# A change to a kernel

A Trainium2 kernel in raw Bass. Each change is traced through the code before it is run; then its result is given, and at the end why.

## The inputs

From the reference program:

~~~python
D_MODEL = 1024
BATCH = 1
SEQ = 256
DEPTH = 1
MIX_WIDTH = D_MODEL
MLA_WIDTH = MIX_WIDTH // 2
RET_WIDTH = MIX_WIDTH - MLA_WIDTH
MLA_HEADS = 4
MLA_NOPE_DIM = 128
MLA_ROPE_DIM = 64
MLA_QK_DIM = MLA_NOPE_DIM + MLA_ROPE_DIM
MLA_V_DIM = MLA_WIDTH // MLA_HEADS
MLA_Q_RANK = 256
MLA_KV_RANK = 128
Q_BLOCK = 128
RET_HEADS = 4
RET_HEAD_DIM = RET_WIDTH // RET_HEADS
RET_CHUNK = 128
MEM_TOKENS = 256
CROSS_HEADS = 4
CROSS_HEAD_DIM = D_MODEL // CROSS_HEADS
N_GROUPS = 4
EXPERTS_PER_GROUP = 8
N_EXPERTS = N_GROUPS * EXPERTS_PER_GROUP
TOP_K = 2
EXPERT_FF = 256
ROPE_BASE = 10000.0
EPS = 1e-6
NEG_INF = -1e30
IN_SPLITS = (MLA_Q_RANK, MLA_KV_RANK, MLA_ROPE_DIM, RET_WIDTH, RET_WIDTH, RET_WIDTH, RET_WIDTH)
IN_COLS = sum(IN_SPLITS)
DEPTH_2 = 2
HEAD_DIM = 64
FOX_HEADS = 8
FOX_WIDTH = FOX_HEADS * HEAD_DIM
POOL_GROUPS = 4
POOL_WINDOWS = (2, 4, 8, 16)
POOL_WIDTH = D_MODEL - FOX_WIDTH
POOL_GROUP_DIM = POOL_WIDTH // POOL_GROUPS
RWKV_HEADS = D_MODEL // HEAD_DIM
def setup_inputs(seed=0):
    out = dict(first_inputs(seed))
    for name, value in second_inputs(seed + 1).items():
        if name != "x":
            out[name + "_2"] = value
    return out
def setup_inputs(seed=0):
    import zlib
    import numpy as np
    out = dict(_drawn_inputs(seed))
    spreads = {}
    factors = {'mla_q_norm_g': 7.082,
     'mla_kv_norm_g': 8.0,
     'mla_q_qk_g': 8.0,
     'mla_k_qk_g': 8.0,
     'ret_gn_g': 13.815,
     'cross_norm_g': 8.0,
     'mem_norm_g': 4.01,
     'cross_q_qk_g': 4.271,
     'cross_k_qk_g': 4.673,
     'hy_f_bias_2': 21.808,
     'hy_q_gain_2': 118.944,
     'hy_k_gain_2': 123.4,
     'rw_k_k_2': 200.0,
     'rw_ln_b_2': 200.0,
     'moe_norm_g': 8.0,
     'router_b_group': 8.0,
     'router_b_expert': 8.0,
     'ffn_norm_2': 3.246,
     'hy_pool_scale_2': 33.063,
     'rw_w0_2': 3.654,
     'rw_w1_2': 8.0,
     'rw_w2_2': 8.0,
     'rw_a0_2': 2.776,
     'rw_a1_2': 3.354,
     'rw_a2_2': 3.321,
     'rw_k_a_2': 20.662,
     'rw_r_k_2': 2.979,
     'rw_ln_w_2': 44.842}
    for name, (base, spread) in spreads.items():
        noise = np.random.default_rng([zlib.crc32(name.encode()), seed]).standard_normal(out[name].shape)
        drawn = base * np.exp(spread * noise) if base else spread * noise
        out[name] = __import__('jax').numpy.asarray(drawn.astype(out[name].dtype))
    for name, factor in factors.items():
        out[name] = (out[name] * factor).astype(out[name].dtype)
    return out
~~~

## The kernel

This version passes the check below. Parts that the changes do not touch are left out, as marked.

~~~python
import itertools
from contextlib import ExitStack
import numpy as np
import concourse.bass as bass
from concourse import mybir
F32 = mybir.dt.float32
R32 = mybir.dt.float32r
I32 = mybir.dt.int32
ALU = mybir.AluOpType
ACT = mybir.ActivationFunctionType
AX = mybir.AxisListType
P = 128
S = 256
T = S // P
D = 1024
KD = D // P
EPS = 1e-6
NEG = -1e30
QR, KVR, RD, RW = 256, 128, 64, 512
H, ND, VD = 4, 128, 128
QK = ND + RD
IN1 = QR + KVR + RD + 4 * RW
G, EPG, FF = 4, 8, 256
FH, HD, FW = 8, 64, 512
# ... lines 25 to 47 left out
    half = 64
# ... lines 49 to 91 left out
    out, at = [], 0
# ... lines 93 to 107 left out
def build(nc, out, phases="ABCDEFGO", **A):
    ctx = ExitStack()
    with ctx:
# ... lines 111 to 123 left out
        def sem(name):
            if name not in sems:
                sems[name] = ctx.enter_context(nc.semaphore(name))
            return sems[name]
# ... lines 128 to 136 left out
        full = {r: sem(f"full_{r}") for r in RINGS}
        moved = {r: sem(f"moved_{r}") for r in RINGS}
# ... lines 139 to 141 left out
        def fill(pe, ring, name):
            n, size = filled[ring], len(RINGS[ring])
            filled[ring] += 1
            jobs[name] = (ring, n)
            if n >= size:
                pe.wait_ge(moved[ring], n - size + 1)
            return RINGS[ring][n % size]
        def take(eng, ring, name):
            n = taken[ring]
            assert jobs[name] == (ring, n), (name, jobs[name], ring, n)
            taken[ring] += 1
            eng.wait_ge(full[ring], n + 1)
            return RINGS[ring][n % len(RINGS[ring])]
        def peek(eng, name):
            ring, n = jobs[name]
            eng.wait_ge(full[ring], n + 1)
            return RINGS[ring][n % len(RINGS[ring])]
        def await_moved(eng, *names):
            need = {}
            for name in names:
                ring, n = jobs[name]
                need[ring] = max(need.get(ring, 0), n + 1)
            for ring, n in need.items():
                eng.wait_ge(moved[ring], n)
# ... lines 166 to 169 left out
        SLOT, SLOTS, MORE = 2048, 8, 5
# ... lines 171 to 179 left out
        def slot_view(slots, parts, kt, cols, as_rounded=False):
# ... lines 181 to 195 left out
        fence = {}
        def unit(name, src, kt, cols, parts=P, slot=None, pieces=None):
# ... lines 198 to 205 left out
        def weights(pe, name, last_job=None):
            n = unit_at[name]
            _, _, slots, value = units[n]
            pe.wait_ge(arrived[slots[0]], value)
            if last_job is not None:
                released[n] = last_job
            return unit_view(name)
        def stream(sp, names):
            for name in names:
# ... lines 215 to 224 left out
                if slots[0] >= SLOTS or name.startswith("f1"):
                    for job in fence.get(name.split(".")[0], ()):
                        ring, k = jobs[job if job in jobs else "cols"]
                        sp.wait_ge(full[ring], k + 1)
                for src, dst in pieces:
                    sp.dma_start(unit_view(name) if dst is None else dst, src).then_inc(arrived[slots[0]], 16)
        def linear_units(name, w, n_cols, k=D):
            kt = k // P
            for c in range(0, n_cols, 512):
                w_ = min(512, n_cols - c)
                step = max(1, min(kt, SLOT // w_))
# ... lines 236 to 256 stand in the diff
                n[0] += 1
# ... lines 258 to 260 left out
        X = sb("X", [P, T, D])
# ... lines 262 to 265 left out
        stat = sb("stat", [P, 256])
# ... lines 267 to 269 left out
        EXTRA = 12288
        work = sb_both("work", WORK)
# ... lines 272 to 274 left out
        ident = C("ident")
        def col(name, n, i=0):
            return cols[:, COL[name] + i:COL[name] + i + n]
        def view(at, *shape, as_rounded=False):
            n = int(np.prod(shape))
            assert at + n <= WORK, (at, n)
            v = rounded("work", at, n) if as_rounded else work[:, at:at + n]
            if len(shape) == 2:
                v = v.rearrange("p (a b) -> p a b", a=shape[0])
            elif len(shape) == 3:
                v = v.rearrange("p (a b c) -> p a b c", a=shape[0], b=shape[1])
            elif len(shape) == 4:
                v = v.rearrange("p (a b c d) -> p a b c d", a=shape[0], b=shape[1], c=shape[2])
            return v
        def view_r(at, *shape):
            return view(at, *shape, as_rounded=True)
        def bc(ap, n, axis):
            v = ap.unsqueeze(axis)
            shape = list(v.shape)
            shape[axis] = n
            return v.to_broadcast(shape)
        hT = view(0, KD, S)
        mixT = view(2048, KD, S)
        xn = view(4096, T, D)
        sq = xn
# ... lines 300 to 305 stand in the diff
                    ready(t)
                nc.scalar.activation(sq[:, t], src[:, t], ACT.Square,
                                     accum_out=stat[:, dst_stat + t:dst_stat + t + 1]).then_inc(sem(f"ss_{u}"), 1)
                act.wait_ge(sem(f"rstd_{u}"), t + 1)
                to, x_ = xn[:, t], src[:, t]
# ... lines 311 to 314 left out
        def rsqrt(pool, dst, src, n, mul, eps, done):
            links["pool"](nc.gpsimd.tensor_scalar(dst, src, mul, eps, ALU.mult, ALU.add))
            nc.gpsimd.tensor_tensor(dst, dst, neghalf[:, 0:n], ALU.pow).then_inc(done, 1)
# ... lines 318 to 322 left out
        def norm_pe(pe, u, xn=xn, tiles=range(T), ring="D"):
            for t in tiles:
                pe.wait_ge(sem(f"xn_{u}"), t + 1)
                for half in range(2):
                    ps = fill(pe, ring, f"hT_{u}.{t}.{half}")
                    for k in range(4):
                        kk = half * 4 + k
                        mm = nc.tensor.transpose(ps[:, k * P:(k + 1) * P], xn[:, t, kk * P:(kk + 1) * P], ident)
                    mm.then_inc(full[ring], 1)
        def norm_dve(dve, u, gain, hT=hT, gi=0, tiles=range(T), gains=None):
            for t in tiles:
                for half in range(2):
                    ps = take(dve, "D", f"hT_{u}.{t}.{half}")
                    nc.vector.tensor_tensor(hT[:, half * 4:half * 4 + 4, t * P:(t + 1) * P],
                                            ps[:, :].rearrange("p (k n) -> p k n", k=4),
                                            bc(col(gain, 4, gi + half * 4) if gains is None else gains[:, half * 4:half * 4 + 4],
# ... lines 339 to 351 stand in the diff
                                           rowsmall[:, 416:420], rowsmall[:, 420:428])
        gain_c = cols[:, P + 2:P + 2 + KD]
        def row_dma(eng, name, r):
            src = A[name]
# ... lines 356 to 390 left out
            nc.tensor.transpose(ps[:, 0:NROWS], rows_in[0:NROWS, :], ident[0:NROWS, 0:NROWS]).then_inc(full["D"], 1)
        def start_dve(dve):
            ps = take(dve, "D", "cols")
            nc.vector.tensor_copy(cols[:, 0:NROWS], ps[:, 0:NROWS]).then_inc(moved["D"], 1)
# ... lines 395 to 421 left out
        def rope(eng, ve, link, x, n, half, t, scratch, step, done=None):
# ... lines 423 to 448 left out
        O = dict(cq=0, ckv=QR, kpe=QR + KVR, rq=448, rk=960, rv=1472, rg=1984)
# ... lines 450 to 452 left out
        memkv = view(22400, T, 2 * D)
# ... lines 454 to 461 left out
        def mixA_pe(pe):
# ... lines 463 to 560 left out
            for t in range(T):
                pe.wait_ge(sem("ro_gated"), t + 1)
                ps = fill(pe, "D", f"roT.{t}")
# ... lines 564 to 571 stand in the diff
                           ps[:, 0:dst.shape[1] * dst.shape[2]].rearrange("p (a b) -> p a b", a=dst.shape[1])
                           ).then_inc(moved["A"], 1)
        def copy_chunk_dve(dve, name, dst):
            ps = take(dve, "D", name)
            nc.vector.tensor_copy(dst, ps[:, 0:dst.shape[1]] if len(dst.shape) == 2 else
                                  ps[:, 0:dst.shape[1] * dst.shape[2]].rearrange("p (a b) -> p a b", a=dst.shape[1])
                                  ).then_inc(moved["D"], 1)
        def mixA_act(act):
# ... lines 580 to 596 left out
            for c, w_ in ((0, 512), (1, 256)):
                ps = take(act, "A", f"uq.{c}.0")
                nc.scalar.copy(qk[:, 0, 0].rearrange("p h d -> p (h d)")[:, c * 512:c * 512 + w_], ps[:, 0:w_]).then_inc(moved["A"], 1)
            for c in range(2):
# ... lines 601 to 603 left out
                nc.scalar.copy(val[:, 0, 2 * c:2 * c + 2], v[:, :, ND:]).then_inc(moved["A"], 1)
            def kv_act(chunks):
                for c in chunks if "B" in phases else ():
# ... lines 607 to 612 stand in the diff
                    nc.scalar.copy(dst[0:n, j, 0:2], ps[0:n, :].rearrange("p (a b) -> p a b", a=2)).then_inc(moved["A"], 1)
            act.wait_ge(sem("nmax"), 1)
            for h in range(H):
                for t, (lo, hi) in enumerate(((0, P), (P, 3 * P))):
                    nc.scalar.activation(sc[:, h, lo:hi], sc[:, h, lo:hi], ACT.Exp, bias=stat[:, 40 + 4 * t + h:41 + 4 * t + h],
                                         accum_out=stat[:, 48 + 4 * t + h:49 + 4 * t + h]).then_inc(sem("exp"), 1)
# ... lines 619 to 628 left out
        def mixA_pool(pool):
# ... lines 630 to 633 left out
            links["pool"](nc.gpsimd.tensor_scalar(stat[:, 20:22], stat[:, 16:18], 1.0 / QR, EPS, ALU.mult, ALU.add))
            links["pool"](nc.gpsimd.tensor_scalar(stat[:, 22:24], stat[:, 18:20], 1.0 / KVR, EPS, ALU.mult, ALU.add))
# ... lines 636 to 641 stand in the diff
            L = links["dve"]
            norm_dve(dve, "a", "attn_norm_g")
            rotary_dve(dve)
            for c in range(5):
                w_ = min(512, IN1 - c * 512)
# ... lines 647 to 663 left out
                nc.vector.tensor_copy(qk[:, 1, 0].rearrange("p h d -> p (h d)")[:, c * 512:c * 512 + w_], ps[:, 0:w_]).then_inc(moved["D"], 1)
# ... lines 665 to 668 left out
                nc.vector.tensor_copy(val[:, 1, 2 * c:2 * c + 2], v[:, :, ND:]).then_inc(moved["D"], 1)
# ... lines 670 to 698 left out
            for j in range(2):
                for kind, dst, n in (("nopeT", nopeT, P), ("ropeT", ropeT, RD)):
                    ps = take(dve, "D", f"{kind}.{j}.1")
                    nc.vector.tensor_copy(dst[0:n, j, 2:4], ps[0:n, :].rearrange("p (a b) -> p a b", a=2)).then_inc(moved["D"], 1)
            await_moved(dve, "ropeT.1.0", "ropeT.1.1")
            for h in range(H):
                ps = take(dve, "D", f"score.{h}")
                nc.vector.tensor_tensor(sc[:, h], ps[:, 0:3 * P], C("cmask"), ALU.add).then_inc(moved["D"], 1)
            await_moved(dve, "score.3")
# ... lines 708 to 713 stand in the diff
                nc.vector.tensor_tensor(sc[:, :, lo:hi], sc[:, :, lo:hi], bc(stat[:, 56 + 4 * t:60 + 4 * t], hi - lo, 2),
# ... lines 715 to 721 left out
                nc.vector.tensor_copy(ro[:, t].rearrange("p h d -> p (h d)"), ps[:, :]).then_inc(moved["D"], 1)
# ... lines 723 to 742 left out
            for t in range(T):
# ... lines 744 to 753 stand in the diff
        def residual_jobs(name, tiles=range(T)):
# ... lines 755 to 759 left out
        DH = D // H
        cq = view(6912, T, D)
        ckT = view(8960, KD, S)
        cqT = view(11008, KD, S)
        csc = view(13056, H, T, S)
        cprT = view(15104, H, T, S)
# ... lines 766 to 814 stand in the diff
                o = (half * 4 + k) * P
# ... lines 816 to 851 stand in the diff
                        i = nc.vector.tensor_tensor(dst[:, half * 4 + j:half * 4 + 4:2, t * P:(t + 1) * P],
                                                    ps[:, :].rearrange("p (k n) -> p k n", k=4)[:, j::2],
                                                    bc(bc(col(gain, 1, j)[:, 0], 2, 1), P, 2), ALU.mult)
# ... lines 855 to 880 stand in the diff
# ... lines 881 to 919 left out
        NE, EPQ, CAP = G * EPG, 4, 32
        NQ = NE // EPQ
# ... lines 922 to 962 left out
        flags = rtv(384, 1, rt=rt2).bitcast(I32)
        if "C" in phases:
            eg, eu, ed = A["expert_w_gate"][0], A["expert_w_up"][0], A["expert_w_down"][0]
            fence["moe"] = ("coT.3",)
            turn = itertools.cycle((0, 1, 2, 3, 8, 9, 10, 11, 12, 4, 5, 6, 7))
            rows8 = lambda w, half: w.rearrange("(p k) n -> p k n", k=KD)[:, 4 * half:4 * half + 4, :]
            def gu_half_unit(q, half, j):
                s, e, name = next(turn), EPQ * q + j, f"moe.gu.{q}.{half}.{j}"
# ... lines 971 to 1009 left out
# ... lines 1010 to 1016 stand in the diff
                    mm = nc.tensor.matmul(ps[:, 0:36], hT[:, k, t * P:(t + 1) * P], wr[:, k, :], start=k == 0, stop=k == KD - 1)
# ... lines 1018 to 1120 left out
        def moe_act(act):
# ... lines 1122 to 1130 left out
                    stepT_act(act, "moe", q - 1, sem("down_moe"))
# ... lines 1132 to 1134 left out
            if "O" in phases:
# ... lines 1136 to 1138 left out
                        stepT_act(act, "ovf", i, sem("down_ovf"), "o")
# ... lines 1140 to 1155 stand in the diff
            tie = C("gidx")
# ... lines 1157 to 1191 left out
            V.tensor_copy(count, ps[:, T * NE:(T + 1) * NE]).then_inc(moved["D"], 1)
# ... lines 1193 to 1277 left out
        hTh, hTl = view_r(6144, KD, S), view_r(0, KD, S)
# ... lines 1279 to 1282 left out
        HIGH_AT = (20480, 22528, 10240, 2048, 4096)
        PIECES = 2
        def split(high, low, value, done):
            links["dve"](nc.vector.tensor_copy(high, value))
            return nc.vector.tensor_tensor(low, value, high.bitcast(F32), ALU.subtract).then_inc(done, 1)
# ... lines 1288 to 1291 left out
        def add_swiglu(ph, u, layer, after, fenced, gu_slots=GU_SLOTS):
# ... lines 1293 to 1308 left out
            def cut(dve, piece_no):
                j, piece = piece_no // PIECES, piece_no % PIECES
                if j >= 3 * n:
                    return
                c, kind = j // 3, j % 3
                if piece == 0:
                    _, _, slots, value = units[unit_at[f"{u}.{'d' if kind == 2 else 'gu'}.{c}"]]
                    dve.wait_ge(arrived[slots[0]], value)
                    before = j - len(HIGH_AT)
                    if before >= 0:
                        cb = before // 3
                        if before % 3 == 2:
                            dve.wait_ge(sem(f"down_{u}"), T * cb + T)
                        else:
                            peek(dve, f"{u}.gu.{T * cb + T - 1}")
                h = high_slot(j)
                k = h.shape[1] // PIECES
                s_ = slice(piece * k, (piece + 1) * k)
                split(h[:, s_], low_slot(j)[:, s_], low_slot(j, False)[:, s_], sem(f"cut_{u}"))
            def gu3_pe(pe, i, middle):
                c, t = i // T, i % T
                released[unit_at[f"{u}.gu.{c}"]] = f"{u}.gu.{T * c + T - 1}"
                ps = fill(pe, "GU", f"{u}.gu.{i}")
# ... lines 1332 to 1337 stand in the diff
                                      k == 0, k == KD - 1)
# ... lines 1339 to 1347 left out
            def down3_pe(pe, i, banks):
# ... lines 1349 to 1353 left out
                for half in range(2):
                    o = slice(half * 512, (half + 1) * 512)
                    for k in range(2):
                        mm = three_passes(banks[2 * t + half][:, :], (s_actTh[:, i % 2, k], s_actTl[:, i % 2, k]),
                                          (high_slot(j)[:, k, o], low_slot(j)[:, k, o]),
# ... lines 1359 to 1372 stand in the diff
                        tr3_pe(pe, i - 1)
# ... lines 1374 to 1377 left out
            def f_act(act):
                norm_act(act, u, X, ready=after(act))
# ... lines 1380 to 1401 stand in the diff
                    if i >= 2:
# ... lines 1403 to 1414 left out
                for t in range(T):
                    dve.wait_ge(sem(f"down_{u}"), T * n - 1 + t)
                    for c in range(2):
# ... lines 1418 to 1423 stand in the diff
                        cut(dve, p_)
# ... lines 1425 to 1443 left out
        def fox_pe(pe):
# ... lines 1445 to 1508 left out
            for t in range(T):
                pe.wait_ge(sem("fgated"), t + 1)
                ps = fill(pe, "A", f"foT.{t}")
# ... lines 1512 to 1519 stand in the diff
                if "O" in phases:
# ... lines 1521 to 1558 left out
        def fox_dve(dve):
# ... lines 1560 to 1585 left out
            V.tensor_scalar(ncumT[0:FH], ps[0:FH, P:3 * P], -1.0, None, ALU.mult).then_inc(moved["D"], 1)
# ... lines 1587 to 1599 left out
                        V.tensor_scalar(fqz[HD:, 1::2, s_], v[HD:], cols[HD:, P:P + 1], None, ALU.mult).then_inc(moved["D"], 1)
                    else:
                        V.tensor_scalar(fkT[:, :, s_], v, cols[:, P + 1:P + 2], None, ALU.mult).then_inc(moved["D"], 1)
# ... lines 1603 to 1617 left out
            for t in range(T):
# ... lines 1619 to 1621 left out
                                ALU.mult).then_inc(moved["D"], 1)
# ... lines 1623 to 1629 stand in the diff
        dxT = view(2048, KD, S)
# ... lines 1631 to 1646 left out
        kk, tmpk = view(3072, D), g_[:, 1]
# ... lines 1648 to 1683 left out
        def rwkv_pe(pe):
# ... lines 1685 to 1752 left out
# ... lines 1753 to 1770 stand in the diff
# ... lines 1771 to 1975 left out
        def rwkv_dve(dve):
# ... lines 1977 to 2000 left out
            V.tensor_copy(fraw.rearrange("p q t c -> p (q t c)"), ps[:, 0:64]).then_inc(moved["D"], 1)
# ... lines 2002 to 2049 left out
            scan_dve(dve, 3)
# ... lines 2051 to 2068 stand in the diff
            for half in range(2):
# ... lines 2070 to 2090 left out
                    V.tensor_tensor(Xi[:, h8], Xi[:, h8], eight(ps), ALU.add).then_inc(moved["D"], 1)
                ps = take(dve, "D", f"dY{lv}.{t}.{half}")
                V.tensor_tensor(Yi[t][:, h8], Yi[t][:, h8], eight(ps), ALU.add).then_inc(moved["D"], 1)
# ... lines 2094 to 2101 left out
                    V.tensor_copy(WZ[:, c, q4, HD:], v[:, :, HD:]).then_inc(moved["D"], 1)
# ... lines 2103 to 2118 left out
                V.tensor_tensor(y, y, ps[w, :].rearrange("p (q d) -> p q d", q=NP_), ALU.add).then_inc(moved["D"], 1)
# ... lines 2120 to 2150 left out
        def group_norm_dve(dve, t):
            group_norm(links["dve"], nc.vector, t, lambda: dve.wait_ge(sem("y_rstd"), t + 1))
            dve.wait_ge(sem("y_done"), t + 1)
# ... lines 2154 to 2229 left out
~~~

## The check

Each version is built for the chip and then run in the instruction-level simulator with its race detector on. The run must end, and the outputs must be finite and agree with the reference within bounds. A version can fail by a data race, a semaphore race, a deadlock, NaN or inf, wrong values, a read of memory that it has not written, or a refusal by the build. The simulator fills memory that was never written with NaN and refuses most reads of bytes that still belong to an earlier tile. The race detector takes semaphore waits and drains, with what follows from them, as order. Queue order serves between TensorE's matmuls and transposes, except in the row-tile case below; on another engine it does not order a compute instruction's write after an earlier compute instruction's read, whatever the distance. It also counts as data races, when nothing orders them, two engines on one PSUM bank and 32-partition quadrant, reads included; two matmuls from different row tiles of one tiling mode into one bank and quadrant; and two Pool instructions in which different Q7 cores both read or both write the same 16 partitions, the cores being counted from each operand's start partition. A wait on an engine's compute instruction covers its earlier compute instructions. Most reads of SBUF or PSUM bytes last written under another tensor's name are refused, padding included.

## Change 1, to the kernel above

~~~diff
--- before.py
+++ after.py
@@ -236,21 +236,38 @@
                 for k0 in range(0, kt, step):
                     unit(f"{name}.{c // 512}.{k0}",
                          w[k0 * P:(k0 + step) * P, c:c + w_].rearrange("(k p) n -> p k n", p=P), step, w_)
-        def linear(pe, name, lhsT, n_cols, rings, k=D, second=None, first_col=0):
+        def linear(pe, name, lhsT, n_cols, rings, k=D, second=None, between=None, first_col=0):
             kt = k // P
-            for c in range(first_col, n_cols, 512):
+            starts = list(range(first_col, n_cols, 512))
+            early = 2 if second is not None else 0
+            order = [(c, 0) for c in starts[:early]] + [(c, 1) for c in starts[:early]]
+            order += [(c, t) for c in starts[early:] for t in range(T)]
+            for c, t in order:
+                if t and c == starts[0] and second is not None:
+                    second()
+                if t and c == starts[1 % len(starts)] and between is not None:
+                    between()
                 w_ = min(512, n_cols - c)
                 step = max(1, min(kt, SLOT // w_))
                 last = f"{name}.{c // 512}.{T - 1}"
                 wv = [weights(pe, f"{name}.{c // 512}.{k0}", last) for k0 in range(0, kt, step)]
-                for t in range(T):
-                    if t and c == 0 and second is not None:
-                        second()
-                    ps = fill(pe, rings[t], f"{name}.{c // 512}.{t}")
-                    for kk in range(kt):
-                        mm = nc.tensor.matmul(ps[:, 0:w_], lhsT[:, kk, t * P:(t + 1) * P],
-                                              wv[kk // step][:, kk % step, :], start=kk == 0, stop=kk == kt - 1)
-                    mm.then_inc(full[rings[t]], 1)
+                ps = fill(pe, rings[t], f"{name}.{c // 512}.{t}")
+                for kk in range(kt):
+                    mm = nc.tensor.matmul(ps[:, 0:w_], lhsT[:, kk, t * P:(t + 1) * P],
+                                          wv[kk // step][:, kk % step, :], start=kk == 0, stop=kk == kt - 1)
+                mm.then_inc(full[rings[t]], 1)
+        def out_linear(pe, name, lhsT, ready, middle):
+            for t in range(T):
+                ready(t)
+                for c in range(2):
+                    if t and c:
+                        middle()
+                    wv = [weights(pe, f"{name}.{c}.{k0}", f"{name}.{c}.{T - 1}") for k0 in (0, 4)]
+                    ps = fill(pe, "D", f"{name}.{c}.{t}")
+                    for k in range(KD):
+                        mm = nc.tensor.matmul(ps[:, :], lhsT[:, k, t * P:(t + 1) * P], wv[k // 4][:, k % 4, :],
+                                              start=k == 0, stop=k == KD - 1)
+                    mm.then_inc(full["D"], 1)
         def chain(eng, name):
             s, n = sem(name), [0]
             def link(ins):
@@ -300,6 +317,7 @@
         pe_fns, dve_fns, act_fns, pool_fns, sp_fns = [], [], [], [], []
         links = {}
         early_cuts = {}
+        first_input = {}
         def norm_act(act, u, src, xn=xn, sq=sq, dst_stat=0, ready=None, by_row=False):
             for t in range(T):
                 if ready is not None:
@@ -339,13 +357,14 @@
                                                P, 2), ALU.mult).then_inc(moved["D"], 1)
         def hT_jobs(u, tiles=range(T)):
             return [f"hT_{u}.{t}.{h}" for t in tiles for h in range(2)]
-        def norm_linear(pe, u, name, n_cols, rings):
+        def norm_linear(pe, u, name, n_cols, rings, first=True, between=None):
             def second():
                 norm_pe(pe, u, tiles=(1,))
                 await_moved(pe, *hT_jobs(u, (1,)))
-            norm_pe(pe, u, tiles=(0,))
+            if first:
+                norm_pe(pe, u, tiles=(0,))
             await_moved(pe, *hT_jobs(u, (0,)))
-            linear(pe, name, hT, n_cols, rings, second=second)
+            linear(pe, name, hT, n_cols, rings, second=second, between=between)
         rows_in = view(18100, P)
         n_const1 = CONST["invf"][1]
         q_g, k_g, bias_e, bias_g, fbias = (rowsmall[:, 0:QK], rowsmall[:, QK:2 * QK], rowsmall[:, 384:416],
@@ -564,8 +583,12 @@
                 for h in range(H):
                     mm = nc.tensor.transpose(ps[:, h * P:(h + 1) * P], ro[:, t, h], ident)
                 mm.then_inc(full["D"], 1)
-            await_moved(pe, "roT.1", "oT.1")
-            linear(pe, "w_out", mixT, D, "DD")
+            pe.wait_ge(sem("ck_scaled"), 1)
+            for t in range(T):
+                for half in range(2):
+                    transposed(pe, "D", f"ckT.{t}.{half}", memkv, t, half)
+            await_moved(pe, "oT.1")
+            out_linear(pe, "w_out", mixT, lambda t: await_moved(pe, f"roT.{t}"), lambda: norm_pe(pe, "b", tiles=(0,)))
         def copy_chunk_act(act, name, dst):
             ps = take(act, "A", name)
             nc.scalar.copy(dst, ps[:, 0:dst.shape[1]] if len(dst.shape) == 2 else
@@ -607,6 +630,8 @@
                     for t in range(T):
                         copy_chunk_act(act, f"w_kv.{c}.{t}", memkv[:, t, c * 512:(c + 1) * 512])
             kv_act((0, 1))
+            await_moved(act, "w_kv.1.1")
+            heads_act(act, "ck", memkv[:, :, 0:D], H, 192, range(T), view(16000, 1, D))
             for j in range(2):
                 for kind, dst, n in (("nopeT", nopeT, P), ("ropeT", ropeT, RD)):
                     ps = take(act, "A", f"{kind}.{j}.0")
@@ -636,6 +661,8 @@
             nc.gpsimd.tensor_tensor(stat[:, 20:24], stat[:, 20:24], neghalf[:, 0:4], ALU.pow).then_inc(sem("rstd_lat"), 1)
             pool.wait_ge(sem("ss_qk"), 1)
             rsqrt(pool, stat[:, 80:96], stat[:, 64:80], 16, 1.0 / QK, EPS, sem("rstd_qk"))
+            pool.wait_ge(sem("ss_ck"), 8)
+            rsqrt(pool, stat[:, 200:208], stat[:, 192:200], 8, 1.0 / DH, EPS, sem("rstd_ck"))
             pool.wait_ge(sem("ro_var"), 1)
             rsqrt(pool, stat[:, 112:120], stat[:, 96:104], 8, 1.0, EPS, sem("ro_rstd"))
         def mixA_dve(dve):
@@ -708,6 +735,8 @@
             L(nc.vector.tensor_reduce(stat[:, 40:44], sc[:, :, 0:P], AX.X, ALU.max, negate=True))
             nc.vector.tensor_reduce(stat[:, 44:48], sc[:, :, P:], AX.X, ALU.max, negate=True).then_inc(sem("nmax"), 1)
             rope_retention(1)
+            dve.wait_ge(sem("rstd_ck"), 1)
+            scale_heads(memkv[:, :, 0:D], H, 200, range(T), sem("ck_scaled"))
             dve.wait_ge(sem("exp"), 8)
             L(nc.vector.reciprocal(stat[:, 56:64], stat[:, 48:56]))
             for t, (lo, hi) in enumerate(((0, P), (P, 3 * P))):
@@ -744,10 +773,13 @@
                 ps = take(dve, "D", f"roT.{t}")
                 nc.vector.tensor_tensor(mixT[:, 4:8, t * P:(t + 1) * P], ps[:, :].rearrange("p (k n) -> p k n", k=4),
                                         bc(col("ret_gn_g", 4), P, 2), ALU.mult).then_inc(moved["D"], 1)
-            residual_dve(dve, "w_out")
-        def residual_dve(dve, name):
-            for c in range(2):
-                for t in range(T):
+            headsT_dve(dve, "ckT", ckT, "cross_k_qk_g", range(T))
+            residual_dve(dve, "w_out", lambda: norm_dve(dve, "b", "cross_norm_g", tiles=(0,)))
+        def residual_dve(dve, name, middle):
+            for t in range(T):
+                for c in range(2):
+                    if t and c:
+                        middle()
                     ps = take(dve, "D", f"{name}.{c}.{t}")
                     nc.vector.tensor_tensor(X[:, t, c * 512:(c + 1) * 512], X[:, t, c * 512:(c + 1) * 512], ps[:, :],
                                             ALU.add).then_inc(moved["D"], 1)
@@ -766,49 +798,54 @@
         if "B" in phases:
             linear_units("w_cq", dram2("cross_w_q"), D)
             linear_units("w_co", dram2("cross_w_o"), D)
-        def heads_act(act, u, src, n, at, sq=sq):
+        def heads_act(act, u, src, n, at, tiles, sq=sq):
             w_ = src.shape[2] // n
-            for t in range(T):
+            for t in tiles:
                 if t and sq.shape[1] == 1:
                     act.wait_ge(sem(f"ss_{u}"), n * t)
                 for h in range(n):
                     nc.scalar.activation(sq[:, t % sq.shape[1], h * w_:(h + 1) * w_], src[:, t, h * w_:(h + 1) * w_], ACT.Square,
                                          accum_out=stat[:, at + n * t + h:at + n * t + h + 1]).then_inc(sem(f"ss_{u}"), 1)
         def cross_pe(pe):
-            norm_T = lambda name, src: [transposed(pe, "D", f"{name}.{t}.{half}", src, t, half)
-                                        for t in range(T) for half in range(2)]
-            pe.wait_ge(sem("ck_scaled"), 1)
-            norm_T("ckT", memkv)
-            norm_linear(pe, "b", "w_cq", D, "AD")
-            pe.wait_ge(sem("cq_scaled"), 1)
-            norm_T("cqT", cq)
-            await_moved(pe, "cqT.1.1")
-            for h in range(H):
-                ps = fill(pe, "D", f"cscore.{h}")
-                for t in range(T):
-                    for k in range(2):
-                        mm = nc.tensor.matmul(ps[:, t * S:(t + 1) * S], cqT[:, 2 * h + k, t * P:(t + 1) * P],
-                                              ckT[:, 2 * h + k, :], start=k == 0, stop=k == 1)
-                mm.then_inc(full["D"], 1)
-            for h in range(H):
-                pe.wait_ge(sem("cprob"), h + 1)
-                ps = fill(pe, "A", f"cprT.{h}")
-                for m in range(T):
-                    for t in range(T):
-                        mm = nc.tensor.transpose(ps[:, m * S + t * P:m * S + (t + 1) * P],
-                                                 csc[:, h, t, m * P:(m + 1) * P], ident)
-                mm.then_inc(full["A"], 1)
-            for h in range(H):
-                await_moved(pe, f"cprT.{h}")
-                ps = fill(pe, "A", f"coT.{h}")
-                for d in range(2):
-                    for m in range(T):
-                        o = D + h * DH + d * P
-                        mm = nc.tensor.matmul(ps[:, d * S:(d + 1) * S], memkv[:, m, o:o + P], cprT[:, h, m],
-                                              start=m == 0, stop=m == 1)
-                mm.then_inc(full["A"], 1)
-            await_moved(pe, "coT.3")
-            linear(pe, "w_co", mixT, D, "DD")
+            def queries(t):
+                pe.wait_ge(sem("cq_scaled"), t + 1)
+                for half in range(2):
+                    transposed(pe, "D", f"cqT.{t}.{half}", cq, t, half)
+            def scores(t):
+                await_moved(pe, f"cqT.{t}.1")
+                for hp in range(2):
+                    ps = fill(pe, "A", f"cscore.{t}.{hp}")
+                    for h in (2 * hp, 2 * hp + 1):
+                        for k in range(2):
+                            mm = nc.tensor.matmul(ps[:, (h % 2) * S:(h % 2 + 1) * S], cqT[:, 2 * h + k, t * P:(t + 1) * P],
+                                                  ckT[:, 2 * h + k, :], start=k == 0, stop=k == 1)
+                    mm.then_inc(full["A"], 1)
+            def outputs(t):
+                for hp in range(2):
+                    pe.wait_ge(sem("cprob"), 2 * t + hp + 1)
+                    ps = fill(pe, "A", f"cprT.{t}.{hp}")
+                    for i in range(2):
+                        for m in range(T):
+                            mm = nc.tensor.transpose(ps[:, (2 * i + m) * P:(2 * i + m + 1) * P],
+                                                     csc[:, 2 * hp + i, t, m * P:(m + 1) * P], ident)
+                    mm.then_inc(full["A"], 1)
+                for hp in range(2):
+                    await_moved(pe, f"cprT.{t}.{hp}")
+                    ps = fill(pe, "A", f"coT.{t}.{hp}")
+                    for i in range(2):
+                        for d in range(2):
+                            h = 2 * hp + i
+                            for m in range(T):
+                                o = D + h * DH + d * P
+                                mm = nc.tensor.matmul(ps[:, (2 * i + d) * P:(2 * i + d + 1) * P], memkv[:, m, o:o + P],
+                                                      cprT[:, h, m, t * P:(t + 1) * P], start=m == 0, stop=m == 1)
+                    mm.then_inc(full["A"], 1)
+                await_moved(pe, f"coT.{t}.1")
+            norm_linear(pe, "b", "w_cq", D, "AD", first=False, between=lambda: queries(0))
+            scores(0)
+            queries(1)
+            scores(1)
+            out_linear(pe, "w_co", mixT, outputs, lambda: norm_pe(pe, "c", tiles=(0,)))
         def transposed(pe, ring, name, src, t, half):
             ps = fill(pe, ring, name)
             for k in range(4):
@@ -816,36 +853,42 @@
                 mm = nc.tensor.transpose(ps[:, k * P:(k + 1) * P], src[:, t, o:o + P], ident)
             mm.then_inc(full[ring], 1)
         def cross_act(act):
-            await_moved(act, "w_kv.3.1")
-            heads_act(act, "ck", memkv[:, :, 0:D], H, 192, view(16000, 1, D))
             norm_act(act, "b", X, ready=after_residual(act, "w_out"))
             for c in range(2):
                 copy_chunk_act(act, f"w_cq.{c}.0", cq[:, 0, c * 512:(c + 1) * 512])
-            await_moved(act, "w_cq.1.0", "w_cq.1.1")
-            heads_act(act, "cq", cq, H, 208)
-            for h in range(H):
-                act.wait_ge(sem("cnmax"), h + 1)
-                for t in range(T):
-                    nc.scalar.activation(csc[:, h, t], csc[:, h, t], ACT.Exp,
-                                         bias=stat[:, 224 + 2 * h + t:225 + 2 * h + t],
-                                         accum_out=stat[:, 232 + 2 * h + t:233 + 2 * h + t]).then_inc(sem("cexp"), 1)
-            for h in range(H):
-                copy_chunk_act(act, f"cprT.{h}", cprT[:, h])
-            for h in range(H):
-                copy_chunk_act(act, f"coT.{h}", mixT[:, 2 * h:2 * h + 2])
+            for t in range(T):
+                await_moved(act, f"w_cq.1.{t}")
+                heads_act(act, "cq", cq, H, 208, (t,))
+            for t in range(T):
+                for hp in range(2):
+                    ps = take(act, "A", f"cscore.{t}.{hp}")
+                    act.wait_ge(sem("cnmax"), 2 * t + hp + 1)
+                    for i in range(2):
+                        n = 4 * t + 2 * hp + i
+                        e = nc.scalar.activation(csc[:, 2 * hp + i, t], ps[:, i * S:(i + 1) * S], ACT.Exp,
+                                                 bias=stat[:, 224 + n:225 + n], accum_out=stat[:, 232 + n:233 + n])
+                    e.then_inc(moved["A"], 1)
+            for t in range(T):
+                for hp in range(2):
+                    ps = take(act, "A", f"cprT.{t}.{hp}")
+                    nc.scalar.copy(cprT[:, 2 * hp:2 * hp + 2, :, t * P:(t + 1) * P],
+                                   ps[:, :].rearrange("p (i m n) -> p i m n", i=2, m=2)).then_inc(moved["A"], 1)
+                for hp in range(2):
+                    ps = take(act, "A", f"coT.{t}.{hp}")
+                    nc.scalar.copy(mixT[:, 4 * hp:4 * hp + 4, t * P:(t + 1) * P],
+                                   ps[:, :].rearrange("p (k n) -> p k n", k=4)).then_inc(moved["A"], 1)
         def cross_pool(pool):
-            pool.wait_ge(sem("ss_ck"), 8)
-            rsqrt(pool, stat[:, 200:208], stat[:, 192:200], 8, 1.0 / DH, EPS, sem("rstd_ck"))
             norm_pool(pool, "b")
-            pool.wait_ge(sem("ss_cq"), 8)
-            rsqrt(pool, stat[:, 216:224], stat[:, 208:216], 8, 1.0, 256 * EPS, sem("rstd_cq"))
-        def scale_heads(dve, x, n, at, done):
-            for t in range(T):
+            for t in range(T):
+                pool.wait_ge(sem("ss_cq"), 4 * t + 4)
+                rsqrt(pool, stat[:, 216 + 4 * t:220 + 4 * t], stat[:, 208 + 4 * t:212 + 4 * t], 4, 1.0, 256 * EPS, sem("rstd_cq"))
+        def scale_heads(x, n, at, tiles, done):
+            for t in tiles:
                 v = x[:, t].rearrange("p (h d) -> p h d", h=n)
                 last = nc.vector.tensor_tensor(v, v, bc(stat[:, at + n * t:at + n * (t + 1)], v.shape[2], 2), ALU.mult)
             last.then_inc(done, 1)
-        def headsT_dve(dve, name, dst, gain):
-            for t in range(T):
+        def headsT_dve(dve, name, dst, gain, tiles):
+            for t in tiles:
                 for half in range(2):
                     ps = take(dve, "D", f"{name}.{t}.{half}")
                     for j in range(2):
@@ -855,26 +898,33 @@
                     i.then_inc(moved["D"], 1)
         def cross_dve(dve):
             L = links["dve"]
-            dve.wait_ge(sem("rstd_ck"), 1)
-            scale_heads(dve, memkv[:, :, 0:D], H, 200, sem("ck_scaled"))
-            headsT_dve(dve, "ckT", ckT, "cross_k_qk_g")
-            norm_dve(dve, "b", "cross_norm_g")
-            for c in range(2):
-                copy_chunk_dve(dve, f"w_cq.{c}.1", cq[:, 1, c * 512:(c + 1) * 512])
+            def scores_max(t):
+                for hp in range(2):
+                    ps = peek(dve, f"cscore.{t}.{hp}")
+                    nc.vector.tensor_reduce(stat[:, 224 + 4 * t + 2 * hp:226 + 4 * t + 2 * hp],
+                                            ps[:, :].rearrange("p (h n) -> p h n", h=2), AX.X, ALU.max,
+                                            negate=True).then_inc(sem("cnmax"), 1)
+            norm_dve(dve, "b", "cross_norm_g", tiles=(1,))
             dve.wait_ge(sem("rstd_cq"), 1)
-            scale_heads(dve, cq, H, 216, sem("cq_scaled"))
-            headsT_dve(dve, "cqT", cqT, "cross_q_qk_g")
-            for h in range(H):
-                copy_chunk_dve(dve, f"cscore.{h}", csc[:, h])
-                await_moved(dve, f"cscore.{h}")
-                nc.vector.tensor_reduce(stat[:, 224 + 2 * h:226 + 2 * h], csc[:, h], AX.X, ALU.max,
-                                        negate=True).then_inc(sem("cnmax"), 1)
-            for h in range(H):
-                dve.wait_ge(sem("cexp"), 2 * h + 2)
-                r = stat[:, 240 + 2 * h:242 + 2 * h]
-                L(nc.vector.reciprocal(r, stat[:, 232 + 2 * h:234 + 2 * h]))
-                nc.vector.tensor_tensor(csc[:, h], csc[:, h], bc(r, S, 2), ALU.mult).then_inc(sem("cprob"), 1)
-            residual_dve(dve, "w_co")
+            scale_heads(cq, H, 216, (0,), sem("cq_scaled"))
+            copy_chunk_dve(dve, "w_cq.0.1", cq[:, 1, 0:512])
+            headsT_dve(dve, "cqT", cqT, "cross_q_qk_g", (0,))
+            copy_chunk_dve(dve, "w_cq.1.1", cq[:, 1, 512:1024])
+            scores_max(0)
+            dve.wait_ge(sem("rstd_cq"), 2)
+            scale_heads(cq, H, 216, (1,), sem("cq_scaled"))
+            headsT_dve(dve, "cqT", cqT, "cross_q_qk_g", (1,))
+            scores_max(1)
+            for t in range(T):
+                for hp in range(2):
+                    await_moved(dve, f"cscore.{t}.{hp}")
+                    n = 4 * t + 2 * hp
+                    r = stat[:, 240 + n:242 + n]
+                    L(nc.vector.reciprocal(r, stat[:, 232 + n:234 + n]))
+                    h2 = slice(2 * hp, 2 * hp + 2)
+                    nc.vector.tensor_tensor(csc[:, h2, t], csc[:, h2, t], bc(r, S, 2), ALU.mult).then_inc(sem("cprob"), 1)
+            dve.wait_ge(sem("gain_c_in"), 16)
+            residual_dve(dve, "w_co", lambda: norm_dve(dve, "c", None, tiles=(0,), gains=gain_c))
         pe_fns.append(("B", cross_pe)); act_fns.append(("B", cross_act))
         pool_fns.append(("B", cross_pool)); dve_fns.append(("B", cross_dve))
         sil = view(10240, 2, FF)
@@ -1010,7 +1060,8 @@
         def moe_pe(pe):
             pe.wait_ge(sem("wr_in"), 32)
             for t in range(T):
-                norm_pe(pe, "c", tiles=(t,))
+                if t:
+                    norm_pe(pe, "c", tiles=(t,))
                 await_moved(pe, *hT_jobs("c", (t,)))
                 ps = fill(pe, "D", f"logit.{t}")
                 for k in range(KD):
@@ -1140,16 +1191,16 @@
                 overflow(act, body)
         def moe_pool(pool):
             if "B" in phases:
-                peek(pool, "coT.3")
+                peek(pool, "coT.1.1")
             pool.dma_start(wr[:, :, 0:G], A["router_w_group"][0].rearrange("(p k) n -> p k n", k=KD)).then_inc(sem("wr_in"), 16)
             pool.dma_start(wr[:, :, G:], A["router_w_expert"][0].rearrange("(p k) n -> p k n", k=KD)).then_inc(sem("wr_in"), 16)
             norm_pool(pool, "c")
         def moe_dve(dve):
             L = links["dve"]
             V = nc.vector
-            dve.wait_ge(sem("gain_c_in"), 16)
-            for t in range(T):
-                norm_dve(dve, "c", None, tiles=(t,), gains=gain_c)
+            for t in range(T):
+                if t:
+                    norm_dve(dve, "c", None, tiles=(t,), gains=gain_c)
                 ps = take(dve, "D", f"logit.{t}")
                 V.tensor_copy(logit[:, t], ps[:, 0:36]).then_inc(moved["D"], 1)
             await_moved(dve, "logit.1")
@@ -1332,6 +1383,8 @@
                 tok = slice(t * P, (t + 1) * P)
                 for k in range(KD):
                     j, kk = 3 * c + k // 4, k % 4
+                    if i < T and kk == 0:
+                        pe.wait_ge(sem(f"input_cut_{u}"), 2 * i + k // 4 + 1)
                     if kk % 2 == 0 and t == 0:
                         pe.wait_ge(sem(f"cut_{u}"), cut_ready(j, kk // 2))
                     mm = three_passes(ps[:, :], (hTh[:, k, tok], hTl[:, k, tok]), (high_slot(j)[:, kk], low_slot(j)[:, kk]),
@@ -1359,14 +1412,11 @@
                                           c == 0 and k == 0, c == n - 1 and k == 1)
                 mm.then_inc(sem(f"down_{u}"), 1)
             def f_pe(pe):
-                norm_pe(pe, u, tiles=(0,))
                 drained(pe, "D", "A")
                 banks = fill(pe, "Y4", f"y_{u}")
                 for i in range(T * n + 1):
                     if i == 1:
                         norm_pe(pe, u, tiles=(1,), ring="N")
-                    if i < T:
-                        pe.wait_ge(sem(f"input_cut_{u}"), i + 1)
                     if i < T * n:
                         gu3_pe(pe, i, (lambda: tr3_pe(pe, i - 1)) if i else None)
                     else:
@@ -1380,22 +1430,11 @@
                 for i in range(T * n):
                     step_act(act, u, i, sil=s_sil)
             def f_dve(dve):
-                if {"E": "D", "G": "F"}[ph] not in phases:
-                    first_cuts(dve)
                 piece = 2 * PIECES
-                for t in range(T):
-                    for half in range(2):
-                        ps = take(dve, "DN"[t], f"hT_{u}.{t}.{half}")
-                        h4, tok = slice(half * 4, half * 4 + 4), slice(t * P, (t + 1) * P)
-                        nc.vector.tensor_tensor(hT[:, h4, tok], ps[:, :].rearrange("p (k n) -> p k n", k=4),
-                                                bc(col("ffn_norm_2", 4, KD * layer + half * 4), P, 2),
-                                                ALU.mult).then_inc(moved["DN"[t]], 1)
-                    await_moved(dve, f"hT_{u}.{t}.1")
-                    split(hTh[:, :, tok], hTl[:, :, tok], hT[:, :, tok], sem(f"input_cut_{u}"))
-                    if t == 0:
-                        for _ in range(PIECES):
-                            cut(dve, piece)
-                            piece += 1
+                for _ in range(PIECES):
+                    cut(dve, piece)
+                    piece += 1
+                input_dve(dve, 1)
                 for i in range(T * n):
                     ps = take(dve, "GU", f"{u}.gu.{i}")
                     dve.wait_ge(sem(f"silu_{u}"), i + 1)
@@ -1418,6 +1457,17 @@
                         last = nc.vector.tensor_tensor(X[:, t, c * 512:(c + 1) * 512], X[:, t, c * 512:(c + 1) * 512],
                                                        BANK[4 + 2 * t + c][:, :], ALU.add)
                     last.then_inc(moved["Y4"] if t else sem(f"added_{u}"), 1)
+            def input_dve(dve, t):
+                for half in range(2):
+                    ring = "DN"[t]
+                    ps = take(dve, ring, f"hT_{u}.{t}.{half}")
+                    h4, tok = slice(half * 4, half * 4 + 4), slice(t * P, (t + 1) * P)
+                    nc.vector.tensor_tensor(hT[:, h4, tok], ps[:, :].rearrange("p (k n) -> p k n", k=4),
+                                            bc(col("ffn_norm_2", 4, KD * layer + half * 4), P, 2),
+                                            ALU.mult).then_inc(moved[ring], 1)
+                    await_moved(dve, f"hT_{u}.{t}.{half}")
+                    split(hTh[:, h4, tok], hTl[:, h4, tok], hT[:, h4, tok], sem(f"input_cut_{u}"))
+            first_input[ph] = lambda dve: input_dve(dve, 0)
             def first_cuts(dve):
                 if ph in phases:
                     for p_ in range(2 * PIECES):
@@ -1512,8 +1562,8 @@
                 for k in range(4):
                     mm = nc.tensor.transpose(ps[:, k * P:(k + 1) * P], fo[:, t, k * P:(k + 1) * P], ident)
                 mm.then_inc(full["A"], 1)
-            await_moved(pe, "foT.1", "fmixed.1")
-            linear(pe, "w_out2", mixT, D, "DD")
+            await_moved(pe, "fmixed.1")
+            out_linear(pe, "w_out2", mixT, lambda t: await_moved(pe, f"foT.{t}"), lambda: norm_pe(pe, "f0", tiles=(0,)))
         def fox_act(act):
             if "C" in phases:
                 await_moved(act, f"x.{NQ - 1}.1.1")
@@ -1623,7 +1673,7 @@
                 await_moved(dve, f"fo.{t}")
                 V.tensor_tensor(fo[:, t], fo[:, t], fproj[:, t, OG:OG + FW], ALU.mult).then_inc(sem("fgated"), 1)
             early_cuts["E"](dve)
-            residual_dve(dve, "w_out2")
+            residual_dve(dve, "w_out2", lambda: first_input["E"](dve))
         pe_fns.append(("D", fox_pe)); act_fns.append(("D", fox_act))
         pool_fns.append(("D", fox_pool)); dve_fns.append(("D", fox_dve))
         add_swiglu("E", "f0", 0, lambda act: after_residual(act, "w_out2"), ("fmixed.1", "fo.1"))
@@ -1753,18 +1803,12 @@
             chunks_pe(pe, 1)
             scan_pe(pe, 2)
             scan_pe(pe, 3)
-            for t in range(T):
+            def outputs(t):
                 pe.wait_ge(sem("y_done"), t + 1)
                 for half in range(2):
                     transposed(pe, "D", f"ryT.{t}.{half}", r_, t, half)
                 await_moved(pe, f"ryT.{t}.1")
-                for c in range(2):
-                    wv = [weights(pe, f"w_ro.{c}.{k0}", f"w_ro.{c}.1") for k0 in (0, 4)]
-                    ps = fill(pe, "D", f"w_ro.{c}.{t}")
-                    for k in range(KD):
-                        mm = nc.tensor.matmul(ps[:, :], mixT[:, k, t * P:(t + 1) * P], wv[k // 4][:, k % 4, :],
-                                              start=k == 0, stop=k == KD - 1)
-                    mm.then_inc(full["D"], 1)
+            out_linear(pe, "w_ro", mixT, outputs, lambda: norm_pe(pe, "f1", tiles=(0,)))
         def turn_pe(pe, t):
             pe.wait_ge(sem("hats"), t + 1)
             for g in range(4):
@@ -2051,18 +2095,23 @@
             moments_dve(dve, 1, range(RH))
             variance_dve(dve, 1)
             for t in range(T):
-                if t:
-                    group_norm_dve(dve, t)
                 for half in range(2):
                     ps = take(dve, "D", f"ryT.{t}.{half}")
                     V.tensor_copy(mixT[:, half * 4:half * 4 + 4, t * P:(t + 1) * P],
                                   ps[:, :].rearrange("p (k n) -> p k n", k=4)).then_inc(moved["D"], 1)
-                if t:
-                    early_cuts["G"](dve)
-                for c in range(2):
-                    ps = take(dve, "D", f"w_ro.{c}.{t}")
-                    x_ = X[:, t, c * 512:(c + 1) * 512]
-                    V.tensor_tensor(x_, x_, ps[:, :], ALU.add).then_inc(moved["D"], 1)
+                if t == 0:
+                    group_norm_dve(dve, 1)
+                    for c in range(2):
+                        ps = take(dve, "D", f"w_ro.{c}.0")
+                        x_ = X[:, 0, c * 512:(c + 1) * 512]
+                        V.tensor_tensor(x_, x_, ps[:, :], ALU.add).then_inc(moved["D"], 1)
+            early_cuts["G"](dve)
+            for c in range(2):
+                if c:
+                    first_input["G"](dve)
+                ps = take(dve, "D", f"w_ro.{c}.1")
+                x_ = X[:, 1, c * 512:(c + 1) * 512]
+                V.tensor_tensor(x_, x_, ps[:, :], ALU.add).then_inc(moved["D"], 1)
         eight = lambda ps: ps[:, :].rearrange("p (h n) -> p h n", h=8)
         def products_dve(dve, t):
             V = nc.vector
~~~

### Trace

**Step 1. Hunks, in order.**
- `linear`: job order for the first two column chunks becomes (c0,0),(c1,0),(c0,1),(c1,1) when `second` is given; `between` hook.
- `out_linear`: new, t outer, ring D, `middle` before (t=1,c=1).
- `first_input` dict; `norm_linear` gains `first`, `between`.
- mixA PE: ckT transposes before `w_out`, waiting `ck_scaled`; `w_out` by `out_linear`.
- mixA ACT/Pool/DVE: `ck` sums of squares (scratch at work 16000), `rstd_ck`, scaling, `headsT_dve` into ckT (8960..11008).
- `residual_dve`: t outer, `middle`.
- cross: names become `cscore.{t}.{hp}`, `cprT.{t}.{hp}`, `coT.{t}.{hp}`; scores move to ring A; Exp reads PSUM; stat 216..248 reindexed.
- moe: `norm_pe`/`norm_dve` of c tile 0 moved into cross; Pool peeks `coT.1.1`.
- swiglu: `input_cut_{u}` counts four; `input_dve`.
- fox and rwkv: `out_linear`, `first_input`.

**Step 2. Ring D from w_out to w_cq.** PE fills ckT.0.0, ckT.0.1, ckT.1.0, ckT.1.1, w_out.0.0, w_out.1.0, w_out.0.1, hT_b.0.0, hT_b.0.1, w_out.1.1. DVE takes ckT by `headsT_dve`, then (0,0), (1,0), (0,1), middle (hT_b.0.*), then w_out.1.1. The orders agree. Then PE fills hT_b.1.0/1, w_cq.0.1, cqT.0.0/1, w_cq.1.1, cqT.1.0/1; DVE takes hT_b.1.*, w_cq.0.1, cqT.0.*, w_cq.1.1, cqT.1.*. These also agree.

**Step 3. Can `queries(0)` deadlock?** It waits `cq_scaled` 1. That needs `rstd_cq` 1, which Pool gives after `ss_cq` 4, which ACT gives after `await_moved(act, "w_cq.1.0")`. Both t=0 chunks are filled before any t=1 chunk, so the chain ends in work already issued. No cycle here.

**Step 4. Ring A in cross.** PE: w_cq.0.0, w_cq.1.0, cscore.0.0, .0.1, .1.0, .1.1, cprT.0.0, .0.1, coT.0.0, .0.1, then the same for t=1. ACT takes them in that order. Could ACT and DVE read a score bank together? DVE peeks and reduces with `then_inc(sem("cnmax"), 1)`; ACT waits `2 * t + hp + 1`: 1, 2, 3, 4. The reduce has finished before Exp starts, and both scalar columns are ready. For t=1, hp=1, n = 6: bias at 230..231, sums at 238..239, reciprocals at 246..247, inside stat's 256.

**Step 5. Shapes.** `cprT[:, 2*hp:2*hp+2, :, 0:128]` is [128,2,2,128]; the bank is 512 columns split 2x2x128. coT puts head 2hp+i, half d at block 2i+d, which matches mixT rows 4hp..4hp+3. `cprob` is waited at 1, 2, 3, 4 against one increment per (t,hp). The values are placed correctly.

**Step 6. mixT overlap.** PE reads mixT token half 0 for w_co while ACT writes half 1. The bytes are disjoint, and `await_moved(pe, f"coT.{t}.1")` orders each half.

**Step 7. Who else names the old jobs?** The name `coT.3` is gone: only coT.0.0, 0.1, 1.0 and 1.1 are filled now. `moe_pool` was updated to `peek(pool, "coT.1.1")`. The printed line `fence["moe"] = ("coT.3",)` is in no hunk, so it stays. Does it raise? `stream` does `ring, k = jobs[job if job in jobs else "cols"]`. "coT.3" is absent, so the lookup silently takes "cols", the transpose of `rows_in` at the very start. The wait `sp.wait_ge(full[ring], k + 1)` is then met long ago.

**Step 8. What did that fence protect?** Slots from 8 up sit in `work` from `EXTRA = 12288`, 2048 words each: slot 8 covers 12288..14336, slot 9 14336..16384, up to 22528 for slot 12. Live in cross are csc at 13056..15104 and cprT at 15104..17152. So slot 8's DMA writes over csc and slot 9's over csc and cprT. Formerly SP waited until the last attention product was full.

**Step 9. Does another wait replace it?** SP is in order, and `turn` begins 0, 1, 2, 3, 8. The units for slots 0..3 come first, and their slot waits are in lines left out. If those slots last held w_co, its release at `w_co.*.1` follows coT.1.1 on PE and would cover the loss. If they held w_cq, the release is at w_cq.*.1, before any score. Each of w_cq and w_co has four units (two chunks of 512, step 4), filling eight slots between them. The turn order 0..3, then 8..12, then 4..7, with the fence placed at the end of attention, fits w_cq in 0..3, free first, and w_co in 4..7, free last. The assignment itself is not printed. On that reading, SP issues the slot 8 load after w_cq.1.1 is full, while PE is at `scores(0)` and ACT has csc still to write, DVE to scale and PE to transpose.

**Step 10. Is the Pool peek an order for SP?** No. It holds only Pool's `wr` loads. An arrival semaphore is waited on by PE in moe, after attention, and does not hold back the DMA's writes. The Trainium skill's DMA page says ordering comes from a semaphore wait before the issue, and none for these bytes remains.

**Step 11. The swiglu input.** `input_cut` now gets two increments per t. PE waits `2*i + k//4 + 1`: 1, 2 for i=0 and 3, 4 for i=1. hTl lies on hT at 0, and split writes the low part in place after the chained high copy; `await_moved` precedes it. The hT_f0 tile 0 take sits between w_out2.0.1 and w_out2.1.1 on both sides. This is consistent.

**Step 12. rwkv.** PE: ryT.0.*, w_ro.0.0, w_ro.1.0, ryT.1.*, w_ro.0.1, hT_f1.0.*, w_ro.1.1. DVE: ryT.0.*, group norm 1, w_ro.*.0, ryT.1.*, cuts, w_ro.0.1, first_input, w_ro.1.1. They match, and `y_done` 2 is served before ryT.1.

**Step 13. moe tile 0.** PE transposes xn of c in `middle` after outputs(1); Pool's peek on coT.1.1 is met by then, so norm_pool c can run. DVE waits `gain_c_in` first. No cycle.

**Step 14. Places not decided.** The mixA occupants of work 16000..17024 and 8960..11008 are left out, so the earlier ck scratch and ckT writes cannot be judged.

**Step 15. Weighing.** The stale `coT.3` fence is the one fault the printed lines support. The expert weight loads into slots 8 and 9 should be unordered with the Exp writes, scaling and transposes of csc and cprT. The race detector should report that before values are compared. The residue of doubt is the unseen slot assignment.

Verdict before the run: it fails with a data race (chance of passing: 12 in 100).

### Result

The version failed with a data race.

~~~text
RaceCondition: Single-core race (core 0)
WRITE(work) without proper synchronization with prior op READ(work) which is PE instruction #417, but this WRITE is only synchronized with PE instructions through #411. The current op is SDMA packets on HWDGE queue of SP (qSPDynamicHW) engines 0,1,2,3,4,5,6,7,8,9,10,11,12,13,14,15 (#64 on engine 0).
Prior Instruction I-637 :  PE Matmult out=[dt.float32@bank6_set:[[512, 128], [1, 256]]] in=[dt.float32@work_set+10240:[[26496, 128], [1, 256]], dt.float32@work_set+12288:[[26496, 128], [1, 128]]] start_tensor_calc=False stop_tensor_calc=True tile_size=(128, 128) tile_position=(0, 0) 
Current Instruction I-11873 :  SP DMACopy wait:S[full_D]>=1 out=[dt.float32@work_set+12288:[[26496, 128], [1, 1024]]] in=[dt.float32@expert_w_gate_set+1024:[[2048, 128], [1, 1024]]] queue=qSPDynamicHW mode=Copy oob_is_err=True cce_op=AluOpType.bypass single_packet=False ant_dge_precooked=True  update:S[arrived_8]+=16
~~~

## Trying a fix

Steps 7 to 10 found it. SP's copy into work 12288, `arrived_8`, carries `full_D`>=1, the "cols" fallback for absent `coT.3`. PE #417 reads 12288 as cqT row 5, 11008 + 5*256, in `scores`; the range also holds csc. The fence has to name `coT.1.1`, attention's last product.

~~~diff
--- before.py
+++ after.py
@@ -1014,5 +1014,5 @@
         if "C" in phases:
             eg, eu, ed = A["expert_w_gate"][0], A["expert_w_up"][0], A["expert_w_down"][0]
-            fence["moe"] = ("coT.3",)
+            fence["moe"] = ("coT.1.1",)
             turn = itertools.cycle((0, 1, 2, 3, 8, 9, 10, 11, 12, 4, 5, 6, 7))
             rows8 = lambda w, half: w.rearrange("(p k) n -> p k n", k=KD)[:, 4 * half:4 * half + 4, :]
~~~

SP now waits on ring A until `coT.1.1` is full. By then PE has read cqT, csc and cprT, and the writes by ACT and DVE that it waited for precede that, so slots 8 and up are free. No part of attention needs an expert unit, so no cycle is seen. The risk is a second fault in left-out lines: early ck scratch, or first inputs written before their bytes in work are free. Chance of passing: 77 in 100.

The patched version passed the check.

The run confirms that waiting for `coT.1.1` removes the race and that neither a deadlock nor a hidden second fault shows; the patched version was not run on a chip. It cures the fault: SP again issues these loads after PE's last attention read, as before the change. Like the old fence, it holds back every load into slots 8 and up, also one into slot 11, 18432..20480, which no printed buffer of attention uses. The forecast's worries about left-out lines were guesses, and the check reported nothing there.

## Why change 1 failed

The rule is that a DMA which overwrites bytes that engines use must be issued after a wait or an explicit drain that covers, directly or through other waits or drains, the engines' last reads and writes of them; an arrival semaphore tells only when the data has landed. It comes from the code and the race message. Before the change `coT.3` was a real job, so the fence held SP until the last attention product. A chip could likewise overwrite the queries before they are read (not run).

The trace in hindsight. Steps 7 and 10 decided it, and their conclusions hold; only the words "It holds only Pool's `wr` loads" in step 10 are too narrow, since `norm_pool(pool, "c")` also follows that peek. Step 8 is incomplete: "Live in cross are csc at 13056..15104 and cprT at 15104..17152" leaves out cqT at 11008..13056, whose part from 12288 lies in slot 8. It also leaves out slot 10, 16384..18432, which covers the end of cprT. The reported pair is therefore a score matmul's read of cqT, not the csc or cprT accesses that steps 8 and 15 name.

Step 9 rested on an unprinted slot assignment. PE coverage through #411, with #417 the sixth score matmul, fits its guess that the release of w_cq was the last order. Step 6 is wrong that ACT writes token half 1 of mixT while PE reads half 0 for w_co: ACT takes `coT.1.0` first, and PE fills it only after the w_co matmuls of half 0. The order is stronger than the step says, so its conclusion stands.

The places that step 14 left open gave no report in the patched version, which holds the same mixA code.

To carry over. When a change renames or splits jobs, search every string that names the old ones, above all where the lookup has a silent default such as `job if job in jobs else "cols"`. Then list all buffers under the fenced slots against what is still to be read.
